# A change to a kernel

A Trainium2 kernel in Tile. Each change is traced through the code before it is run; then its result is given, and at the end why.

## The inputs

From the reference program:

~~~python
D_MODEL = 1024
BATCH = 1
SEQ = 1024
DEPTH = 1
N_ATT_HEADS = 8
HEAD_DIM = 64
ATT_WIDTH = N_ATT_HEADS * HEAD_DIM
Q_BLOCK = 128
CONV_WIDTH = 512
CONV_K = 3
N_GROUPS = 4
EXPERTS_PER_GROUP = 4
N_EXPERTS = N_GROUPS * EXPERTS_PER_GROUP
TOP_K_IN_GROUP = 2
D_EXPERT = 256
PLE_DIM = 256
EPS = 1e-6
NEG_INF = -1e30
PROJ_SIZES = (ATT_WIDTH, ATT_WIDTH, ATT_WIDTH, N_ATT_HEADS,
              CONV_WIDTH, CONV_WIDTH, CONV_WIDTH, D_MODEL, D_MODEL)
PROJ_WIDTH = 3 * ATT_WIDTH + N_ATT_HEADS + 3 * CONV_WIDTH + 2 * D_MODEL
kernel_name = "hybrid_fox_shortconv_hmoe_block"
_drawn_inputs = setup_inputs
def setup_inputs(seed: int = 0) -> dict:
    key = jax.random.key(seed)
    ks = jax.random.split(key, 24)
    L, D = DEPTH, D_MODEL
    f32 = jnp.float32
    def nrm(k, shape, scale):
        return jax.random.normal(k, shape, f32) * scale
    def gain(k, shape):
        return 1.0 + 0.05 * jax.random.normal(k, shape, f32)
    return {
        "x": nrm(ks[0], (BATCH, SEQ, D), 1.0),
        "p": nrm(ks[1], (DEPTH, BATCH, SEQ, PLE_DIM), 1.0),
        "attn_norm_g": gain(ks[2], (L, D)),
        "w_in": nrm(ks[3], (L, D, PROJ_WIDTH), D ** -0.5),
        "b_f": 1.0 + 3.0 * jax.random.uniform(ks[4], (L, N_ATT_HEADS), f32),
        "q_norm_g": gain(ks[5], (L, HEAD_DIM)),
        "k_norm_g": gain(ks[6], (L, HEAD_DIM)),
        "conv_w": nrm(ks[7], (L, CONV_K, CONV_WIDTH), CONV_K ** -0.5),
        "w_out_att": nrm(ks[8], (L, ATT_WIDTH, D), ATT_WIDTH ** -0.5),
        "w_out_conv": nrm(ks[9], (L, CONV_WIDTH, D), CONV_WIDTH ** -0.5),
        "w_o": nrm(ks[10], (L, D, D), D ** -0.5),
        "ffn_norm_g": gain(ks[11], (L, D)),
        "w_rg": nrm(ks[12], (L, D, N_GROUPS), D ** -0.5),
        "b_rg": nrm(ks[13], (L, N_GROUPS), 0.01),
        "w_re": nrm(ks[14], (L, D, N_EXPERTS), D ** -0.5),
        "b_re": nrm(ks[15], (L, N_EXPERTS), 0.01),
        "w_gate": nrm(ks[16], (L, N_EXPERTS, D, D_EXPERT), D ** -0.5),
        "w_up": nrm(ks[17], (L, N_EXPERTS, D, D_EXPERT), D ** -0.5),
        "w_down": nrm(ks[18], (L, N_EXPERTS, D_EXPERT, D), D_EXPERT ** -0.5),
        "ple_norm_g": gain(ks[19], (L, D)),
        "w_pg": nrm(ks[20], (L, D, D), D ** -0.5),
        "w_ple": nrm(ks[21], (L, PLE_DIM, D), PLE_DIM ** -0.5),
    }
def setup_inputs(seed=0):
    import zlib
    import numpy as np
    out = dict(_drawn_inputs(seed))
    spreads = {}
    factors = {'q_norm_g': 4.421, 'k_norm_g': 4.69, 'b_rg': 7.815, 'b_re': 7.338, 'ple_norm_g': 6.962}
    for name, (base, spread) in spreads.items():
        noise = np.random.default_rng([zlib.crc32(name.encode()), seed]).standard_normal(out[name].shape)
        drawn = base * np.exp(spread * noise) if base else spread * noise
        out[name] = __import__('jax').numpy.asarray(drawn.astype(out[name].dtype))
    for name, factor in factors.items():
        out[name] = (out[name] * factor).astype(out[name].dtype)
    return out
~~~

## The kernel

This version passes the check below. Parts that the changes do not touch are left out, as marked.

~~~python
import itertools
from contextlib import ExitStack
import concourse.bass as bass
import concourse.tile as tile
from concourse import mybir
from concourse.bass import ds
from concourse._compat import with_exitstack
F32 = mybir.dt.float32
F32R = mybir.dt.float32r
BF = mybir.dt.bfloat16
FP16 = mybir.dt.float16
I32 = mybir.dt.int32
AF = mybir.ActivationFunctionType
ALU = mybir.AluOpType
AX = mybir.AxisListType
PSUM = bass.MemoryType.PSUM
S = 1024
D = 1024
NT = 8
H = 8
DH = 64
PAIRS = 4
E = 16
C = 176
EPS = 1e-6
WARM = 64
WOJ = (1, 1, 1, 1, 1, 1, 1, 1)
WOEP = (1, 4, 7)
EA = 1
WRAW = 10
OVR = 2
NPL = 3
NPW = 4
FIRST = ('AhB0l1aC23hlDhblx',)
OVE = 8
NQ = 6
NG = 1
NR = 6
GR = ([0, 1], [2], [3])
B0 = C + 64
LAST = 'kAkBaokCDbpkopkkkk'
LEAD = 8
FO = 5
XEV = (0, 1, 0, 1)
XS = 16.0
QS = 4.0
KS = 16.0
GS = 4096.0
HS = 256.0
PS = XS * HS
GPOOL = [6, 7]
POB = 4
MASK = 60000.0
QNB = 2
@with_exitstack
def trunk_layer(ctx: ExitStack, tc: tile.TileContext, x, wq0, wq, wc, wgb, wga, wA, wB, wo, wr,
                we, wpg, wple, pT, vecs, gains, out):
    nc = tc.nc
    def f(ap):
        return ap.bitcast(F32)
    def pool(stack, name, bufs=1, **kw):
        return stack.enter_context(tc.tile_pool(name=name, bufs=bufs, reuse_waits="tile", **kw))
# ... lines 63 to 67 left out
    h2_d = tc.dram_tile([S, 2 * D], FP16, name="h2d")
    mark_d = tc.dram_tile([1, 1], F32, name="mark")
    pl_d = tc.dram_tile([S, D], F32, name="pld")
    JB = C // 128
# ... lines 72 to 75 left out
    vt = const.tile([128, 64], F32, name="vt")
    nc.sync.dma_start(vt, vecs)
    identF = const.tile([128, 128], F32, name="identF")
# ... lines 79 to 81 left out
    identB = const.tile([128, 128], BF, name="identB")
# ... lines 83 to 85 left out
    identH = const.tile([128, 128], FP16, name="identH")
    nc.gpsimd.memset(identH, 1.0)
    nc.gpsimd.affine_select(identH, identH, pattern=[[1, 128]], compare_op=ALU.is_equal, fill=0.0,
                            base=0, channel_multiplier=-1)
    mh = const.tile([128, 1], F32, name="mh")
    nc.vector.memset(mh, -0.5)
    def rsqrt(dst, src, n, parts, bias=EPS, eng=nc.vector):
        eng.tensor_scalar(dst, src, 1.0 / n, bias, op0=ALU.mult, op1=ALU.add)
        nc.gpsimd.tensor_tensor(dst, dst, mh.to_broadcast(parts), op=ALU.pow)
    def split(hi, lo, src, lo_eng=None, scale=None):
        if scale is not None:
            nc.scalar.activation(hi, src, AF.Copy, scale=scale)
            nc.vector.scalar_tensor_tensor(lo, src, scale, hi, op0=ALU.mult, op1=ALU.subtract)
            return
        nc.scalar.activation(hi, src, AF.Copy)
        (lo_eng or nc.vector).tensor_tensor(lo, src, f(hi), op=ALU.subtract)
    def mm3(acc, whi, wlo, xhi, xlo, k, nk):
        nc.tensor.matmul(acc, lhsT=whi, rhs=xhi, start=k == 0, stop=False)
        nc.tensor.matmul(acc, lhsT=whi, rhs=xlo, start=False, stop=False)
        nc.tensor.matmul(acc, lhsT=wlo, rhs=xhi, start=False, stop=k == nk - 1)
    def bank(tag, bufs):
        return ps.tile([128, 512], F32, name=tag, tag=tag, bufs=bufs)
    def acc_bank():
        return bank("acc", 2)
    def tr_bank():
        return bank("tr", 2)
    def s_bank():
        return bank("s", 3)
    def o_bank():
        return bank("o", 1)
    def row_norm(work, xt, gb, ht, xg=None, grow=1.0):
        junk = [s_bank(), s_bank()]
        ss = work.tile([128, 4], F32, name="rn_ss", bufs=2)
# ... lines 119 to 130 left out
    def transpose_split(src, hi, lo, scale=None):
        for g in range(2):
            tr = tr_bank()
            for c in range(4):
                nc.tensor.transpose(tr[:, c * 128:(c + 1) * 128],
                                    src[:, (4 * g + c) * 128:(4 * g + c + 1) * 128], identF)
            t3 = tr.rearrange("p (c t) -> p c t", c=4)
            split(hi[:, 4 * g:4 * g + 4], lo[:, 4 * g:4 * g + 4], t3, scale=scale)
    hstack = ExitStack()
    hp = pool(hstack, "hT")
    hTh = hp.tile([128, 8, S], FP16, name="hTh")
    hTl = hp.tile([128, 8, S], FP16, name="hTl")
    bmh = hp.tile([128, 4, S], FP16, name="bmh")
    bml = hp.tile([128, 4, S], FP16, name="bml")
    astack = ExitStack()
    ap_ = pool(astack, "att", side="right")
    gA = ap_.tile([128, D], F32, name="base", bufs=3)
    cs = ap_.tile([8, S], F32, name="cs")
    mask = ap_.tile([128, 128], FP16, name="mask")
# ... lines 150 to 152 left out
    identM = ap_.tile([128, 128], FP16, name="identM")
    nc.gpsimd.tensor_scalar(identM, identH, MASK, 0.0, op0=ALU.mult, op1=ALU.add)
    gqk = ap_.tile([128, 4, DH], F32, name="gqk")
    def tokens_load(t):
        xt = ap_.tile([128, D], F32, name="P", bufs=4)
        nc.sync.dma_start(xt, x[t * 128:(t + 1) * 128, :])
        return xt
    def tokens_in(t, xt=None):
        if xt is None:
            xt = tokens_load(t)
        if t in GPOOL:
            nc.gpsimd.tensor_tensor(xg := ap_.tile([128, D], F32, name="base", bufs=3), xt, gA, op=ALU.mult)
            row_norm(ap_, xt, None, xg, xg)
            xt = xg
        else:
            row_norm(ap_, xt, gA, xt)
        transpose_split(xt, hTh[:, :, t * 128:(t + 1) * 128], hTl[:, :, t * 128:(t + 1) * 128], XS)
    def wq_raw(p, k):
        if p == 0 and k > 2:
            raw = (ap_.tile([128, S], F32, name="hl", bufs=2) if k < 5 else
                   ap_.tile([128, 2 * S], F32, name="pTr", bufs=3))[:, :392]
        else:
            raw = ap_.tile([128, 392], F32, name="wraw", bufs=3)
        if p == 0:
            nc.sync.dma_start(raw, wq0[:, k, :])
        else:
            nc.gpsimd.dma_start(raw[:, :384], wq[p - 1, :, k, :])
        return raw
    def load_wq(p, raws=None):
        w = 392 if p == 0 else 384
        ws = []
        for k in range(8):
# ... lines 185 to 188 left out
            wh = ap_.tile([128, 392], FP16, name="wqh", bufs=9)
            wl = ap_.tile([128, 392], FP16, name="wql", bufs=9)
# ... lines 191 to 193 left out
    def project(p, t, w, ws, V, fz, KQ):
# ... lines 195 to 203 left out
        sq = ap_.tile([128, 256], F32, name="sq", bufs=2)
        nc.scalar.activation(sq, acc[:, :256], AF.Square)
        ss = ap_.tile([128, 8], F32, name="ss", bufs=2)
        nc.vector.tensor_reduce(ss[:, 0:4], sq.rearrange("p (h d) -> p h d", h=4), axis=AX.X, op=ALU.add)
        rsqrt(ss[:, 4:8], ss[:, 0:4], DH, [128, 4], EPS * PS * PS, nc.gpsimd)
        qn = ap_.tile([128, 4, DH], F32, name="qn", bufs=QNB)
# ... lines 210 to 217 left out
        rows = ap_.tile([128, 2, 3, 2, DH], FP16, name="rows", bufs=2)
# ... lines 219 to 224 left out
    def forget(hf, fz):
        tmp = ap_.tile([128, 5, 4, 8], F32, name="ft", bufs=1)
# ... lines 227 to 237 left out
        tr = tr_bank()
# ... lines 239 to 243 left out
        rows = [ap_.tile([128, S], F32, name="P", bufs=4) for _ in range(2)]
        c0s = ap_.tile([8, 4], F32, name="c0s", bufs=1)
# ... lines 246 to 250 left out
    def chunks(s, i):
        n = 256 * s + 128 * (i + 1)
        return [(c, min(512, n - c)) for c in range(0, n, 512)]
    def attend_s(p, s, hd, KQ):
        n = 256 * (s + 1)
        base = ap_.tile([128, S], F32, name="base", bufs=3)
        nc.gpsimd.dma_start(base[:, :n], brow[s][2 * p + hd:2 * p + hd + 1, :].to_broadcast([128, n]))
        pT_ = ap_.tile([128, 8, 2, 256], FP16, name="pTr", bufs=3)
        st = ap_.tile([128, 5, 2], F32, name="st", bufs=3)
        pts = []
        for i in range(2):
            qt = 2 * s + i
            nk = (qt + 1) * 128
            pt = ap_.tile([128, S], F32, name="P", bufs=4)
# ... lines 265 to 285 left out
        for i in range(2):
            qt = 2 * s + i
            r = st[:, 4, i:i + 1]
            hl = ap_.tile([128, 8, 2, 128], FP16, name="hl", bufs=2)
# ... lines 290 to 295 left out
    def attend_v(p, s, hd, P, V):
# ... lines 297 to 304 left out
        yl = ap_.tile([128, 256], F32, name="sq", bufs=2)
        y = ap_.tile([64, 256], F32, name="yo", bufs=2)
# ... lines 307 to 313 left out
    def block_in(m):
        p, t = blocks[m]
        if t == 0:
            W8[p] = load_wq(p, raw0 if p == 0 else None)
            st8["KQ", p] = ap_.tile([128, 6, S], FP16, name="KQ", bufs=2)
            st8["V", p] = ap_.tile([128, 2, 8, 128], FP16, name="V", bufs=2)
        if p == 0 and t % 4 == 0:
            st8["f", t // 4] = ap_.tile([128, 4, 8], F32, name="fz", bufs=2)
        yield from project(p, t, *W8[p], st8["V", p], st8.get(("f", t // 4)), st8["KQ", p])
    def block_out(m):
        p, t = blocks[m]
        if p == 0 and t % 4 == 3:
            with tc.high_priority(offset=30):
                forget(t // 4, st8["f", t // 4])
        yield 0
    def scores(n):
        p, s, hd = units[n]
        yield from attend_s(p, s, hd, st8["KQ", p])
    def values(n):
        p, s, hd = units[n]
        yield from attend_v(p, s, hd, st8.pop(("P", n)), st8["V", p])
# ... lines 335 to 339 left out
    def fill_load(i):
        if i < len(jobs):
            kind, j = jobs[i]
            FR[i] = ap_.tile([128, 1024], F32, name="fraw", bufs=2)
            nc.gpsimd.dma_start(FR[i], wc[j, "CUB".index(kind)] if kind in "CUB" else (wga if kind == "g" else wgb)[j])
    def fill_split(i):
        if i < len(jobs):
            raw = FR.pop(i)
            wh = ap_.tile([128, 1024], FP16, name="fwh", bufs=2)
            wl = ap_.tile([128, 1024], FP16, name="fwl", bufs=2)
            for h in range(2):
                hs = slice(h * 512, (h + 1) * 512)
                split(wh[:, hs], wl[:, hs], raw[:, hs], scale=HS)
            FW[i] = [t.rearrange("p (k m) -> p k m", k=8) for t in (wh, wl)]
    def fill_done(kind, j, h, a):
        hs = slice(h * 512, (h + 1) * 512)
        if kind == "C" or kind == "g":
            if h == 0:
                conv[kind] = ap_.tile([128, S], F32, name="fg", bufs=3)
# ... lines 359 to 361 left out
        elif kind == "U":
            if h == 0:
                conv["cu"] = ap_.tile([128, S + 2], F32, name="cu", bufs=1)
                nc.gpsimd.memset(conv["cu"][:, 0:2], 0.0)
            cu = conv["cu"]
            nc.vector.scalar_tensor_tensor(cu[:, 2 + h * 512:2 + (h + 1) * 512], a, 1.0 / PS, conv["C"][:, hs],
                                           op0=ALU.mult, op1=ALU.mult)
            if h == 1:
                tt = conv["t"] = ap_.tile([128, S], F32, name="fg", bufs=3)
# ... lines 371 to 381 left out
        halves = [(i, h) for i in range(len(jobs)) for h in range(2)]
# ... lines 383 to 399 left out
    def fill_halves(n):
        if n < 24:
            return 2 if n < 2 else 1
        return (1, 1, 2, 2)[units[n][1]]
# ... lines 404 to 420 left out
    def drain(*gens):
        for g in gens:
            for _ in g:
                pass
    def weave(main, points, fill, total):
        used = 0
        for i in range(points):
            next(main)
            while used < total * (i + 1) / points:
                c = next(fill, None)
                if c is None:
                    break
                used += c
        drain(main, fill)
    order = ExitStack()
    extra = filler()
    for m in range(LEAD):
# ... lines 438 to 443 left out
        if m + 2 + 0 < NT and m + 2 + 0 >= 2:
            if m == 0:
                for i in range(2, 2 + 0):
                    tokens_in(i)
            tokens_in(m + 2 + 0, xs.get(m + 2))
        if m in (5, 6):
            drain(itertools.islice(extra, 8))
        if not True:
            drain(block_in(m))
# ... lines 453 to 455 left out
    for n in range(len(units)):
# ... lines 457 to 462 left out
        if n + LEAD < len(blocks):
            proj = block_in(n + LEAD)
            fills.append(itertools.islice(proj, FO))
            total += 8 * 480
        if n + LEAD - 1 < len(blocks):
            fills.append(block_out(n + LEAD - 1))
        if n + LEAD < len(blocks):
            fills.append(proj)
        fills.append(itertools.islice(extra, 8 * fill_halves(n)))
        total += fill_halves(n) * 8 * 640
        weave(values(n), units[n][1] + 1, itertools.chain(*fills), total)
    order.close()
    drain(extra)
# ... lines 476 to 479 left out
    yh = yp.tile([128, 4, S], FP16, name="yh")
    yl_ = yp.tile([128, 4, S], FP16, name="yl")
# ... lines 482 to 484 left out
    cp = pool(cstack, "conv", side="right")
    pieces = itertools.count()
    def wpiece(src, kn, pl_=None):
        i = next(pieces)
        pl_, n = (cp, 2) if pl_ is None and i % 2 == 0 else (ep, 2)
        raw = pl_.tile([128, 1024], F32, name="wraw", bufs=2 if pl_ is cp else 1)
        nc.sync.dma_start(raw, src)
        wh = pl_.tile([128, 1024], FP16, name="wh", bufs=n)
        wl = pl_.tile([128, 1024], FP16, name="wl", bufs=n)
        split(wh, wl, raw, scale=HS)
        return (wh.rearrange("p (k m) -> p k m", k=kn), wl.rearrange("p (k m) -> p k m", k=kn))
    def gt_(n=5):
        return ep.tile([128, S], F32, name="g", bufs=n)
    def feat_mm(wp, h):
        acc = acc_bank()
        for k in range(8):
            mm3(acc, wp[0][:, k], wp[1][:, k], hTh[:, k, h * 512:(h + 1) * 512],
                hTl[:, k, h * 512:(h + 1) * 512], k, 8)
        return acc
# ... lines 504 to 521 left out
    for p in range(4):
        yr = cp.tile([128, 1024], F32, name="wraw", bufs=2)
# ... lines 524 to 529 left out
    mTh = mp.tile([128, 8, S], FP16, name="mTh")
    mTl = mp.tile([128, 8, S], FP16, name="mTl")
    wp_ = pool(mstack, "wo")
    wos = []
    def wo_in():
        k = len(wos)
        raw = wp_.tile([128, D], F32, name="woraw", bufs=1) if k not in WOEP else ep.tile([128, D], F32, name="wraw", bufs=1)
        nc.sync.dma_start(raw, wo[:, k, :])
        wh = wp_.tile([128, D], FP16, name="woh", bufs=8)
        wl = wp_.tile([128, D], FP16, name="wol", bufs=8)
        split(wh, wl, raw, scale=HS)
        wos.append((wh, wl))
    def merge_in(j):
        if j % 2 == 0:
            wAs.append(wpiece(wA[j // 2], 4, ep))
        ga, gb = gt_(), gt_()
        for t, d in ((ga, sga_d), (gb, cgb_d)):
            nc.sync.dma_start(t, d[j])
        nc.scalar.activation(ga, ga, AF.Sigmoid)
        return ga, gb
    def merge(j, ga, gb):
        wAp = wAs[j // 2]
        jj = slice((j % 2) * 128, (j % 2 + 1) * 128)
        for h in range(2):
            hs = slice(h * 512, (h + 1) * 512)
            a = acc_bank()
            for k in range(4):
                mm3(a, wAp[0][:, k, jj], wAp[1][:, k, jj], yh[:, k, hs], yl_[:, k, hs], k, 4)
            nc.vector.scalar_tensor_tensor(ga[:, hs], a, 1.0 / PS, ga[:, hs], op0=ALU.mult, op1=ALU.mult)
            nc.gpsimd.tensor_tensor(ga[:, hs], ga[:, hs], gb[:, hs], op=ALU.add)
            split(mTh[:, j, hs], mTl[:, j, hs], ga[:, hs], scale=XS)
# ... lines 561 to 574 left out
    x2 = xp.tile([128, NT, D], F32, name="x2")
    lg = xp.tile([128, NT, 20], F32, name="lg")
# ... lines 577 to 579 left out
    wpl = plep.tile([128, 2, D], F32, name="wpl")
# ... lines 581 to 584 left out
    pTs = [pl_.tile([128, 2, n * 128], F32, name=f"pT{n}") for n, pl_ in ((NPL, plp0), (NT - NPL, plep))]
    fstack = ExitStack()
    fp = pool(fstack, "fw", side="right")
    gF = fp.tile([128, D], F32, name="gF")
    nc.sync.dma_start(gF, gains[1:2, :].to_broadcast([128, D]))
    nc.vector.tensor_scalar(gF, gF, XS, None, op0=ALU.mult)
    wrt = fp.tile([128, 8, 20], F32, name="wrt")
    wrf = fp.tile([128, 4, 20], F32, name="wrf")
    wrb = fp.tile([128, 8, 60], BF, name="wrb")
    wrp = fp.tile([128, 8, 2, 20], FP16, name="wrp")
# ... lines 595 to 602 left out
    def out_proj(t, h, mid=None):
        tok = slice(t * 128, (t + 1) * 128)
        hs = slice(h * 512, (h + 1) * 512)
        a = acc_bank()
        for k in range(8):
            if k == 5 and mid:
                mid()
            wh, wl = wos[k]
            nc.tensor.matmul(a, lhsT=mTh[:, k, tok], rhs=wh[:, hs], start=k == 0, stop=False)
            nc.tensor.matmul(a, lhsT=mTl[:, k, tok], rhs=wh[:, hs], start=False, stop=False)
            nc.tensor.matmul(a, lhsT=mTh[:, k, tok], rhs=wl[:, hs], start=False, stop=k == 7)
        nc.vector.scalar_tensor_tensor(x2[:, t, hs], a, 1.0 / PS, x2[:, t, hs], op0=ALU.mult, op1=ALU.add)
    def norm2(t):
        h2 = fp.tile([128, D], F32, name="h2", bufs=1)
        rs = row_norm(fp, x2[:, t], gF, h2)
        hs = fp.tile([128, 2, D], FP16, name="h2s", bufs=2)
        nc.scalar.activation(hs[:, 0], h2, AF.Copy)
        nc.vector.tensor_tensor(hs[:, 1], h2, hs[:, 0], op=ALU.subtract)
        nc.scalar.dma_start(h2_d[t * 128:(t + 1) * 128, :], hs.rearrange("p a d -> p (a d)"))
        hT2 = fp.tile([128, 2, 8, 128], FP16, name="hT2", bufs=2)
        nc.sync.dma_start_transpose(hT2.rearrange("p a k t -> p (a k) t"), hs.rearrange("p a d -> p (a d)"))
        return hT2
    def router_rows(t, hT2):
        rb = o_bank()
        for k in range(8):
            nc.tensor.matmul(rb[:, :40], lhsT=hT2[:, 0, k], rhs=wrp[:, k].rearrange("p a e -> p (a e)"), start=k == 0,
                             stop=False)
            nc.tensor.matmul(rb[:, :20], lhsT=hT2[:, 1, k], rhs=wrp[:, k, 0], start=False, stop=k == 7)
        sm = fp.tile([128, 20], F32, name="sm", bufs=2)
        nc.vector.tensor_reduce(sm, rb[:, :40].rearrange("p (w e) -> p e w", e=20), axis=AX.X, op=ALU.add)
        nc.vector.scalar_tensor_tensor(lg[:, t], sm, 1.0 / PS, vt[:, 14:34], op0=ALU.mult, op1=ALU.add)
    def pieces(src, parts, rest, eng, extra):
        nc.scalar.activation(parts[0], src, AF.Copy)
        nc.vector.tensor_tensor(rest, src, parts[0], op=ALU.subtract)
        if extra:
            extra()
        nc.scalar.activation(parts[1], rest, AF.Copy)
        eng.tensor_tensor(parts[2], rest, parts[1], op=ALU.subtract)
    def x2_t(t, g, fast=False, extra=None):
        xT = [fp.tile([128, 512], BF, name=f"x2T{i}", bufs=1) for i in range(3)]
        rest = fp.tile([128, 512], F32, name="rest", bufs=1)
        tr = tr_bank()
        for c in range(4):
            nc.tensor.transpose(tr[:, c * 128:(c + 1) * 128], x2[:, t, (4 * g + c) * 128:(4 * g + c + 1) * 128], identF)
        pieces(tr, xT, rest, nc.vector if fast else nc.gpsimd, extra)
        return xT
    def router_mm(t, xT, rs):
        rb = o_bank()
        nb = sum(len(p) == 3 for p in xT)
        for k in range(8):
            kk = slice((k % 4) * 128, (k % 4 + 1) * 128)
            if len(xT[k // 4]) == 1:
                nc.tensor.matmul(rb[:, 60:80], lhsT=xT[1][0][:, kk], rhs=wrf[:, k - 4], start=k == 4, stop=k == 7)
                continue
            for i in range(3):
                nc.tensor.matmul(rb[:, :60], lhsT=xT[k // 4][i][:, kk], rhs=wrb[:, k], start=k == 0 and i == 0,
                                 stop=k == 4 * nb - 1 and i == 2)
        sm = fp.tile([128, 20], F32, name="sm", bufs=2)
        nc.vector.tensor_reduce(sm, rb[:, :100 - 20 * nb].rearrange("p (w e) -> p e w", e=20), axis=AX.X, op=ALU.add)
        nc.vector.scalar_tensor_tensor(lg[:, t], sm, rs, vt[:, 14:34], op0=ALU.mult, op1=ALU.add)
    def gt(name, shape, dt=F32):
        return gp.tile([128] + shape, dt, name=name)
    def bc(ap, shape):
        return ap.to_broadcast([128] + shape)
    V_ = nc.vector
# ... lines 668 to 689 left out
    NM = 16 * -(-C // 128)
# ... lines 691 to 693 left out
    CUTS = (0, 4, 6, NT)
# ... lines 695 to 700 left out
    def slot_table(tb, new, n, a, b, last):
        w = b - a
        for c in range(2):
            for t in range(w):
                A = new([128], FP16)
                B = new([n], FP16)
                V_.tensor_scalar(A, lane, jlo[:, c, a + t:a + t + 1], None, op0=ALU.is_equal)
                V_.tensor_scalar(B, lane[:, :n], slot[:, c, a + t:a + t + 1], tokid[:, a + t:a + t + 1],
                                 op0=ALU.is_equal, op1=ALU.mult)
                nc.tensor.matmul(tb[:, :n], lhsT=A, rhs=B, start=c == 0 and t == 0 and a == 0,
                                 stop=last and c == 1 and t == w - 1)
    def place(ts, hi):
        V_.scalar_tensor_tensor(jlo[:, :, ts], hi, -128.0, rank[:, :, ts], op0=ALU.mult, op1=ALU.add)
        V_.scalar_tensor_tensor(slot[:, :, ts], hi, float(E), eid[:, :, ts], op0=ALU.mult, op1=ALU.add)
    def route(a, b, tb):
        n = b - a
        ts = slice(a, b)
        def tmp(name, shape, dt=F32):
            return rt.tile([128] + shape, dt, name=f"{name}{n}")
        x = lg[:, ts].rearrange("p t (s e) -> p (t s) e", e=4)
        G = tmp("G", [5 * n, 4, 4], BF)
        Q = tmp("Q", [5 * n, 4, 4], BF)
        xj, xi = bc(x[:, :, None, :], [5 * n, 4, 4]), bc(x[:, :, :, None], [5 * n, 4, 4])
        V_.tensor_tensor(Q, xj, xi, op=ALU.is_equal)
        V_.tensor_tensor(G, xj, xi, op=ALU.is_gt)
        V_.tensor_tensor(Q, Q, bc(low[:, None], [5 * n, 4, 4]), op=ALU.mult)
        V_.tensor_tensor(G, G, Q, op=ALU.add)
        cr = tmp("cr", [5 * n * 4])
        V_.tensor_reduce(cr, G.rearrange("p s i j -> p (s i) j"), axis=AX.X, op=ALU.add)
        R = tmp("R", [2, n, 5, 4], BF)
        V_.tensor_tensor(R.rearrange("p c t s e -> p c (t s e)"), bc(cr[:, None], [2, 20 * n]),
                         bc(both[:, :, None], [2, 20 * n]), op=ALU.is_equal)
        OH = tmp("OH", [2, n, 4, 4], BF)
# ... lines 734 to 762 left out
        slot_table(tb, lambda sh, dt: rt.tile([128] + sh, dt, name=f"oh{sh[0]}", bufs=4), NM,
# ... lines 764 to 767 left out
        V_.tensor_reduce(gm, gl, axis=AX.X, op=ALU.max)
# ... lines 769 to 772 left out
        V_.tensor_reduce(gv, ge, axis=AX.X, op=ALU.add)
# ... lines 774 to 777 left out
        V_.tensor_reduce(v, w, axis=AX.X, op=ALU.add)
# ... lines 779 to 782 left out
        V_.tensor_scalar(den, ed, 1.0, None, op0=ALU.add)
# ... lines 784 to 793 left out
    for t in range(NT - 1):
# ... lines 795 to 803 left out
        if t in CUTS[1:3]:
            i = CUTS.index(t)
            for _ in route(CUTS[i - 1], t, tb):
                pass
    def ple_mm(t, h, get=acc_bank):
        a = get()
        pTt, i = (pTs[0], t) if t < NPL else (pTs[1], t - NPL)
        for k in range(2):
            nc.tensor.matmul(a, lhsT=pTt[:, k, i * 128:(i + 1) * 128],
                             rhs=wpl[:, k, h * 512:(h + 1) * 512], start=k == 0, stop=k == 1)
        return a
    def ple_out(t, po):
        nc.scalar.dma_start(pl_d[t * 128:(t + 1) * 128, :], po)
    T = NT - 1
    ET = mybir.EngineType
# ... lines 819 to 822 left out
    ss = fp.tile([128, 4], F32, name="rn_ss", bufs=2)
    nc.scalar.activation(sq[0], x2[:, T, :512], AF.Square, accum_out=ss[:, 0:1])
    last = [x2_t(T, 0, True)]
    h2 = fp.tile([128, D], F32, name="h2", bufs=1)
    nc.gpsimd.tensor_tensor(h2[:, :512], x2[:, T, :512], gF[:, :512], op=ALU.mult)
    out_proj(T, 1)
    tr = tr_bank()
    for c in range(4):
        nc.tensor.transpose(tr[:, c * 128:(c + 1) * 128], x2[:, T, (4 + c) * 128:(5 + c) * 128], identF)
    xf = wp_.tile([128, D], F32, name="woraw", bufs=1)[:, :512]
    nc.scalar.activation(xf[:, :256], tr[:, :256], AF.Copy)
    V_.tensor_copy(xf[:, 256:], tr[:, 256:])
    nc.scalar.activation(sq[1], x2[:, T, 512:], AF.Square, accum_out=ss[:, 1:2])
    last.append([xf])
# ... lines 837 to 842 left out
    h2T = plep.tile([128, 2, D], FP16, name="h2T")
    nc.scalar.activation(h2T[:, 0], h2, AF.Copy, scale=ss[:, 3:4])
    nc.sync.dma_start(h2_d[T * 128:, 0:D], h2T[:, 0])
    V_.scalar_tensor_tensor(h2T[:, 1], h2, ss[:, 3:4], h2T[:, 0], op0=ALU.mult, op1=ALU.subtract)
    nc.sync.dma_start(h2_d[T * 128:, D:], h2T[:, 1])
    fstack.close()
    mstack.close()
    ring = (pool(ctx, "wring"), WRAW, 14, 14)
    def ring_tile(name, i):
        return ring[0].tile([128, 1024], F32 if i == 1 else FP16, name=name, bufs=ring[i])
    def wring(src, gain=None):
        raw = ring_tile("wraw", 1)
        nc.sync.dma_start(raw, src)
        wh = ring_tile("wh", 2)
        wl = ring_tile("wl", 3)
        split(wh, wl, raw, scale=HS if gain is None else gain)
        return wh, wl
    po = [ring_tile("wraw", 1) for _ in range(NPW)]
    def evac(t, h, a):
        nc.scalar.activation(po[t][:, h * 512:(h + 1) * 512], a, AF.Copy)
        if h:
            ple_out(t, po[t])
    evac(0, 0, p00)
    third = route(CUTS[2], NT, tb)
    next(third)
    w0 = []
    def gate_hi(ws, src):
        i = len(ws)
        raw = ring_tile("wraw", 1)
        nc.sync.dma_start(raw, src(i))
        wh = ring_tile("wh", 2)
        wl = ring_tile("wl", 3)
        nc.scalar.activation(wh, raw, AF.Copy, scale=HS)
        ws.append((wh, wl, raw))
    def gate_lo(w):
        wh, wl, raw = w
        V_.scalar_tensor_tensor(wl, raw, HS, wh, op0=ALU.mult, op1=ALU.subtract)
    def w0_hi():
        gate_hi(w0, lambda i: we[0, :, i * 1024:(i + 1) * 1024])
    def w0_lo(i):
        gate_lo(w0[i])
    def ple_at(t, h, get):
        if t < NPL:
            evac(t, h, ple_mm(t, h, get))
    ple_at(0, 1, acc_bank)
    next(third)
    ple_at(1, 0, tr_bank)
    w0_hi()
    next(third)
    ple_at(1, 1, tr_bank)
    w0_hi()
    tk = V_.tensor_copy(toki, tb[:, :NM])
# ... lines 895 to 902 left out
    pstack.close()
    xstack = ExitStack()
    xq = pool(xstack, "moe", side="right")
    NB = (4, 2)
    gpg = plep.tile([128, 8], F32, name="gpg")
    V_.tensor_scalar(gpg, vt[:, 56:64], HS, None, op0=ALU.mult)
    tails = [xq.tile([128, 2 * D], FP16, name=f"xtail{i}") for i in range(2)]
    for tl in tails:
        nc.gpsimd.memset(tl.bitcast(F32), 0.0)
    turns = itertools.cycle(tails)
    def expert_in(n, idx):
        tiles = [(0, 128)] if n <= 128 else [(0, 128), (128, n - 128)]
        xg = []
        for b, (o, r) in enumerate(tiles):
            xt = next(turns) if b else xq.tile([128, 2 * D], FP16, name="xg", bufs=NB[0])
            nc.gpsimd.indirect_dma_start(out=xt[:r], out_offset=None, in_=h2_d,
                                         in_offset=bass.IndirectOffsetOnAxis(ap=idx[b][:r], axis=0))
            xg.append(xt)
        return tiles, xg
    def expert_t(n, tiles, xg, xT=None, groups=range(4)):
        if xT is None:
            xT = xq.tile([128, 8, 2, C], FP16, name="xT", bufs=NB[1])
        for g in groups:
            tr = tr_bank().bitcast(FP16)
            t4 = tr.rearrange("p (c h t) -> p c h t", c=2, h=2)
            for b, (o, r) in enumerate(tiles):
                for c in range(2):
                    for h in range(2):
                        at = h * D + (2 * g + c) * 128
                        nc.tensor.transpose(t4[:, c, h, o:o + 128], xg[b][:, at:at + 128], identH)
            x4 = xT[:, 2 * g:2 * g + 2, :, :n]
            if XEV[g]:
                V_.tensor_copy(x4, t4[:, :, :, :n])
            else:
                nc.scalar.activation(x4, t4[:, :, :, :n], AF.Copy)
        return xT
    def gate_up(src):
        ws = []
        for i in range(4):
            gate_hi(ws, src)
            gate_lo(ws[i])
        return ws
    def expert_half(n, xT, ws, ft, u):
        w = ws[2 * ft + u]
        wh, wl = [t.rearrange("p (k m) -> p k m", k=8) for t in w[:2]]
        a = acc_bank() if u == 0 else bank("s", 3)
        for k in range(8):
            nc.tensor.matmul(a[:, :n], lhsT=wh[:, k], rhs=xT[:, k, 0, :n], start=k == 0, stop=False)
            nc.tensor.matmul(a[:, :n], lhsT=wh[:, k], rhs=xT[:, k, 1, :n], start=False, stop=False)
        for k in range(8):
            nc.tensor.matmul(a[:, :n], lhsT=wl[:, k], rhs=xT[:, k, 0, :n], start=False, stop=k == 7)
        return a
    hids, done = [], []
    def expert_act(n, ga, up):
        sg = xq.tile([128, C], F32, name="sg", bufs=2)
        nc.scalar.activation(sg[:, :n], ga[:, :n], AF.Sigmoid, scale=1.0 / PS)
        V_.scalar_tensor_tensor(sg[:, :n], ga[:, :n], 1.0 / PS, sg[:, :n], op0=ALU.mult, op1=ALU.mult)
        V_.scalar_tensor_tensor(sg[:, :n], up[:, :n], XS / PS, sg[:, :n], op0=ALU.mult, op1=ALU.mult)
        hq = xq.tile([128, B0 + 128], FP16, name="hq", bufs=4)
        nc.scalar.activation(hq[:, :n], sg[:, :n], AF.Copy)
        hids.append(V_.tensor_tensor(hq[:, B0:], sg[:, :128], hq[:, :128], op=ALU.subtract))
        if n > 128:
            nc.gpsimd.memset(hq[:, n:192], 0.0)
            V_.tensor_tensor(hq[:, 192:B0], sg[:, 128:n], hq[:, 128:n], op=ALU.subtract)
        return hq
    def expert_hid(n, xT, ws, ft):
        return expert_act(n, *[expert_half(n, xT, ws, ft, u) for u in range(2)])
    def expert_out(b, o, r, hid, wd, ydst, via=None):
        yt = xq.tile([128, D], F32, name="xg", bufs=NB[0]) if via else xq.tile([128, D], F32, name="yt", bufs=NB[1])
        for h in range(2):
            hs = slice(h * 512, (h + 1) * 512)
            a = bank("s", 3)
            for k in range(2):
                hq = hid[k]
                wh, wl = wd[k]
                if b:
                    def both():
                        nc.tensor.matmul(a[:B0 - 128], lhsT=hq[:, 128:B0], rhs=wh[:, hs], start=k == 0, stop=k == 1)
                    if k == 0:
                        both()
                    nc.tensor.matmul(a[:r], lhsT=hq[:, 128:128 + r], rhs=wl[:, hs], start=False, stop=False)
                    if k:
                        both()
                    continue
                nc.tensor.matmul(a, lhsT=hq[:, :128], rhs=wh[:, hs], start=k == 0, stop=False)
                nc.tensor.matmul(a, lhsT=hq[:, B0:], rhs=wh[:, hs], start=False, stop=False)
                nc.tensor.matmul(a, lhsT=hq[:, :128], rhs=wl[:, hs], start=False, stop=k == 1)
            if b:
                nc.scalar.activation(yt[64:64 + r, hs], a[64:64 + r], AF.Copy, scale=1.0 / PS)
                done.append(V_.scalar_tensor_tensor(yt[:r, hs], a[:r], 1.0 / PS, yt[64:64 + r, hs], op0=ALU.mult, op1=ALU.add))
            elif h:
                nc.scalar.activation(yt[:, hs], a, AF.Copy, scale=1.0 / PS)
            else:
                V_.tensor_scalar(yt[:, hs], a, 1.0 / PS, None, op0=ALU.mult)
        (via or nc.scalar).dma_start(ydst(b, r), yt[:r])
    def down_w(src):
        return [wring(src(4)), wring(src(5))]
    def idx_of(e):
        return [toki[:, e:e + 1], toki[:, E + e:E + e + 1]]
    def we_src(e):
        return lambda i: we[e, :, i * 1024:(i + 1) * 1024]
    xin = {e: expert_in(C, idx_of(e)) for e in range(2)}
    ws = w0
    xTs = {0: expert_t(C, *xin[0], None, [0])}
    w0_lo(3)
    expert_t(C, *xin[0], xTs[0], [1])
    a3 = ple_mm(3, 1, s_bank)
    expert_t(C, *xin[0], xTs[0], [2, 3])
    evac(3, 1, a3)
    mark = nc.sync.dma_start(mark_d, xin[0][1][1][0:1, 0:2].bitcast(F32))
    with tc.issue_after(mark.ins):
        wd = down_w(we_src(0))
    window.close()
    with tc.issue_after(tk.ins):
        next(third)
        cnt = gt("cnt", [4])
        sl7 = gt("sl7", [2 * NT])
# ... lines 1020 to 1023 left out
        cnt1 = gp.tile([1, 4], F32, name="cnt1")
        V_.tensor_reduce(cnt1[:, 0:1], cT[:1, :128], axis=AX.X, op=ALU.max)
        over = gp.tile([1, 1], I32, name="over")
        V_.tensor_scalar(over, cnt1[:, 0:1], float(C), None, op0=ALU.is_ge)
    def put(e):
        return lambda b, r: Y_d[e * C + b * 128:e * C + b * 128 + r, :]
# ... lines 1030 to 1034 left out
    lows = iter([(e, i) for e in (1, 2) for i in range(4)])
    for e, seq in enumerate(FIRST):
        with tc.issue_after(mark.ins):
            halves, acts, nx = {}, [], None
            xT = xTs.pop(e)
            for c in seq:
                if c in "ABCD":
                    i = "ABCD".index(c)
                    halves[c] = expert_half(C, xT, allw[e], i // 2, i % 2)
                elif c in "0123":
                    nx = expert_t(C, *xin[e + 1], nx, [int(c)])
                elif c == "h":
                    we_, i = next(his)
                    gate_hi(allw[we_], we_src(we_))
                elif c == "l":
                    we_, i = next(lows)
                    gate_lo(allw[we_][i])
                elif c == "w":
                    wds[e] = wds.get(e, []) + [wring(we_src(e)(4 + len(wds.get(e, []))))]
                elif c == "x":
                    xin[e + 2] = expert_in(C, idx_of(e + 2))
                elif c in "op":
                    expert_out("op".index(c), *prev[0]["op".index(c)], *prev[1:])
                else:
                    acts.append(expert_act(C, *[halves[k] for k in ("AB", "CD")[len(acts)]]))
            xTs[e + 1] = nx
            prev = (xin.pop(e)[0], acts, wds[e], put(e))
    e0 = len(FIRST)
    order.close()
    order.enter_context(tc.manual_schedule(engines={ET.PE}))
    for e in range(e0, E - 1):
# ... lines 1066 to 1068 left out
        with ExitStack() as held:
            if e < 3:
                held.enter_context(tc.issue_after(mark.ins))
            if e < E:
# ... lines 1073 to 1080 left out
                            gate_lo(ws[i])
                wd = down_w(we_src(e))
                if e + 2 < E:
                    xin[e + 2] = expert_in(C, idx_of(e + 2))
                xT, nx = xTs.pop(e), None
                hid = [expert_hid(C, xT, ws, 0)]
                if e + 1 < E:
                    nx = expert_t(C, *xin[e + 1], None, GR[0])
            if prev:
                expert_out(0, *prev[0][0], *prev[1:])
            if e < E:
                g1 = expert_half(C, xT, ws, 1, 0)
                if nx:
                    expert_t(C, *xin[e + 1], nx, GR[1])
                u1 = expert_half(C, xT, ws, 1, 1)
                hid.append(expert_act(C, g1, u1))
                if nx:
                    xTs[e + 1] = expert_t(C, *xin[e + 1], nx, GR[2])
            if prev:
                expert_out(1, *prev[0][1], *prev[1:])
            if e < E:
                prev = (xin.pop(e)[0], hid, wd, put(e))
    wps = []
    ws = gate_up(we_src(E - 1))
    wd = down_w(we_src(E - 1))
    xT = xTs.pop(E - 1)
    order.close()
    order.enter_context(tc.manual_schedule(engines={ET.PE, ET.Activation, ET.DVE}))
    own, halves, acts = xin[E - 1][0], {}, []
    for c in LAST:
        if c in "ABCD":
            i = "ABCD".index(c)
            halves[c] = expert_half(C, xT, ws, i // 2, i % 2)
        elif c == "k":
            k = len(wps)
            wps.append(wring(wpg[:, k, :], gain=gpg[:, k:k + 1]))
        elif c in "op":
            expert_out("op".index(c), *prev[0]["op".index(c)], *prev[1:], via=nc.sync if prev[0] is own else nc.gpsimd)
            if c == "p":
                prev = (own, acts, wd, put(E - 1))
        else:
            acts.append(expert_act(C, *[halves[k] for k in ("AB", "CD")[len(acts)]]))
    pos = [ring_tile("wraw", 1) for _ in range(NPW, NT)]
    def ple_late(i, get):
        t, h = NPW + i // 2, i % 2
        a = ple_mm(t, h, get)
        nc.scalar.activation(pos[t - NPW][:, h * 512:(h + 1) * 512], a, AF.Copy)
    def mix(t, tile_):
        for c in range(2):
            yg = tile_()
            got = nc.gpsimd.indirect_dma_start(out=yg, out_offset=None, in_=Y_d,
                                               in_offset=bass.IndirectOffsetOnAxis(ap=loci[:, c, t:t + 1], axis=0))
            V_.scalar_tensor_tensor(x2[:, t], yg, gate_m[:, c, t:t + 1], x2[:, t], op0=ALU.mult, op1=ALU.add)
        return got
    for i in range(NQ):
        ple_late(i, acc_bank if i % 4 < 2 else tr_bank)
    for t in range(NG):
        mix(t, lambda: xq.tile([128, D], F32, name="xg", bufs=NB[0]))
    order.close()
    xstack.close()
    NB = (2, 1)
    xq = pool(xstack, "over", side="right")
    ring = (xq, 2, OVR, OVR)
    with tc.If(ov > 0):
        tball = xq.tile([128, 128], I32, name="tball")
        thr = xq.tile([128, 7], F32, name="thr")
        nc.gpsimd.iota(thr, pattern=[[128, 7]], base=128, channel_multiplier=0, allow_small_or_imprecise_dtypes=True)
        cmp = xq.tile([128, 2 * NT, 7], F32, name="cmp")
        V_.tensor_tensor(cmp, bc(rank.rearrange("p c t -> p (c t)")[:, :, None], [2 * NT, 7]),
                         bc(thr[:, None, :], [2 * NT, 7]), op=ALU.is_ge)
        jhi = xq.tile([128, 2, NT], F32, name="jhi")
# ... lines 1152 to 1154 left out
        slot_table(tb2, lambda sh, dt: xq.tile([128] + sh, dt, name="xg", bufs=NB[0]), 128, 0, NT, True)
        V_.tensor_copy(tball, tb2[:, :128])
        with tc.For_i(JB * E, 8 * E, E) as jb:
            with tc.For_i(0, E) as ev:
                ix = xq.tile([128, 1], I32, name="ix")
                V_.tensor_copy(ix, tball[:, ds(jb + ev, 1)])
                def src(i):
                    return we[ds(ev, 1), :, i * 1024:(i + 1) * 1024].rearrange("a p m -> (a p) m")
                tl, xg = expert_in(128, [ix])
                xT = expert_t(128, tl, xg)
                ws, hid = [], []
                for ft in range(2):
                    for _ in range(2):
                        gate_hi(ws, src)
                        gate_lo(ws[-1])
                    hid.append(expert_hid(128, xT, ws, ft))
                expert_out(0, 0, 128, hid, down_w(src), lambda b, r: Yo_d[ds((jb + ev - JB * E) * 128, 128), :])
        ro = xq.tile([128, 2, NT], F32, name="ro")
        go = xq.tile([128, 2, NT], F32, name="go")
        lo_ = xq.tile([128, 2, NT], I32, name="lo_")
        V_.scalar_tensor_tensor(go, rank, float(C), gate.rearrange("p t c -> p c t"), op0=ALU.is_ge, op1=ALU.mult)
        V_.tensor_scalar(ro, jhi, float(JB), float(-JB), op0=ALU.max, op1=ALU.add)
        V_.scalar_tensor_tensor(ro, ro, float(E), eid, op0=ALU.mult, op1=ALU.add)
        V_.scalar_tensor_tensor(ro, ro, 128.0, jlo, op0=ALU.mult, op1=ALU.add)
        V_.tensor_copy(lo_, ro)
        for t in range(NT):
            for c in range(2):
                yg = xq.tile([128, D], F32, name="xg", bufs=NB[0])
                nc.gpsimd.indirect_dma_start(out=yg, out_offset=None, in_=Yo_d,
                                             in_offset=bass.IndirectOffsetOnAxis(ap=lo_[:, c, t:t + 1], axis=0))
                V_.scalar_tensor_tensor(x2[:, t], yg, go[:, c, t:t + 1], x2[:, t], op0=ALU.mult, op1=ALU.add)
    xstack.close()
    ip = pool(ctx, "fin", side="right")
    def combine(t):
        if t >= NG:
            got = mix(t, lambda: ip.tile([128, D], F32, name="yg", bufs=4))
        if t >= NPW:
            return pos[t - NPW]
        plt = ip.tile([128, D], F32, name="plt", bufs=2)
        with ExitStack() as held:
            if t >= NG:
                held.enter_context(tc.issue_after(got.ins))
            nc.gpsimd.dma_start(plt, pl_d[t * 128:(t + 1) * 128, :])
        return plt
    def turn(t):
        xh = ip.tile([128, 8, 128], FP16, name="xh", bufs=2)
        xl = ip.tile([128, 8, 128], FP16, name="xl", bufs=2)
        transpose_split(x2[:, t], xh, xl, 1.0)
        return xh, xl, row_norm(ip, x2[:, t], None, None, grow=HS)
    def final(t, plt, xh, xl, rs, mid):
        tok = slice(t * 128, (t + 1) * 128)
        ot = ip.tile([128, D], F32, name="ot", bufs=3)
        edges = (0, 512, 1024) if t < NT - 1 else (0, 512, 768, 1024)
        for lo, hi in zip(edges, edges[1:]):
# ... lines 1209 to 1220 left out
            if lo == 0:
                nx = mid()
        if t < NT - 1:
            nc.scalar.dma_start(out[0, tok, :], ot)
        return nx
    order.enter_context(tc.manual_schedule(engines={ET.PE}))
    with tc.high_priority():
# ... lines 1228 to 1239 left out
def layouts(i):
# ... lines 1241 to 1243 left out
    def kmaj(w):
        return w.reshape(w.shape[0] // 128, 128, w.shape[1]).transpose(1, 0, 2)
    w_in = kmaj(a["w_in"][0])
    q, k, v, fl, B_, C_, u_, ga, gb = np.split(w_in, [512, 1024, 1536, 1544, 2056, 2568, 3080, 4104], axis=2)
    def pair(p):
        s = slice(p * 128, (p + 1) * 128)
        return [q[:, :, s], k[:, :, s], v[:, :, s]]
    def chunks(w, n):
        m = w.shape[2] // n
        return np.stack([w[:, :, j * m:(j + 1) * m].reshape(128, -1) for j in range(n)])
# ... lines 1254 to 1272 left out
    vecs[:, 0] = np.tile(a["q_norm_g"][0], 2)
    vecs[:, 1] = np.tile(a["k_norm_g"][0], 2)
# ... lines 1275 to 1286 left out
    o["gains"][2, :256] = np.concatenate([np.tile(a["q_norm_g"][0], 2), np.tile(a["k_norm_g"][0], 2)])
    return {n: ac(z) for n, z in o.items()}
_ORDER = ["x", "wq0", "wq", "wc", "wgb", "wga", "wA", "wB", "wo", "wr", "we", "wpg", "wple", "pT", "vecs", "gains"]
def kernel(**inputs):
# ... lines 1291 to 1297 left out
    for name in _ORDER:
        a = laid[name]
        arrays[f"in_{name}_dram"] = a
        args.append(nc.dram_tensor(f"in_{name}_dram", a.shape, _mybir.dt.from_np(a.dtype), kind="ExternalInput").ap())
    args.append(nc.dram_tensor("out_0_dram", (1, 1024, 1024), _mybir.dt.float32, kind="ExternalOutput").ap())
# ... lines 1303 to 1307 left out
~~~

## The check

Each version is built for the chip and then run in the instruction-level simulator with its race detector on. The run must end, and the outputs must be finite and agree with the reference within bounds. A version can fail by a data race, a semaphore race, a deadlock, NaN or inf, wrong values, a read of memory that it has not written, or a refusal by the build. The simulator fills memory that was never written with NaN and refuses most reads of bytes that still belong to an earlier tile. Tile gives a tile its slot at its first write; tiles of one tag take their slots in the order in which the code first writes them, while other ready work may be reordered; a deadlock over slots is found when the kernel is built.

## Change 1, to the kernel above

~~~diff
--- before.py
+++ after.py
@@ -903,38 +903,49 @@
     pstack.close()
     xstack = ExitStack()
     xq = pool(xstack, "moe", side="right")
-    NB = (4, 2)
+    NB = (4, 3)
     gpg = plep.tile([128, 8], F32, name="gpg")
     V_.tensor_scalar(gpg, vt[:, 56:64], HS, None, op0=ALU.mult)
     tails = [xq.tile([128, 2 * D], FP16, name=f"xtail{i}") for i in range(2)]
     for tl in tails:
         nc.gpsimd.memset(tl.bitcast(F32), 0.0)
-    turns = itertools.cycle(tails)
-    def expert_in(n, idx):
+    def expert_in(n, idx, e=0):
         tiles = [(0, 128)] if n <= 128 else [(0, 128), (128, n - 128)]
         xg = []
         for b, (o, r) in enumerate(tiles):
-            xt = next(turns) if b else xq.tile([128, 2 * D], FP16, name="xg", bufs=NB[0])
-            nc.gpsimd.indirect_dma_start(out=xt[:r], out_offset=None, in_=h2_d,
+            xt = tails[e // 2 % 2] if b else xq.tile([128, 2 * D], FP16, name="xg", bufs=NB[0])
+            at = 64 * (e % 2) if b else 0
+            nc.gpsimd.indirect_dma_start(out=xt[at:at + r], out_offset=None, in_=h2_d,
                                          in_offset=bass.IndirectOffsetOnAxis(ap=idx[b][:r], axis=0))
             xg.append(xt)
         return tiles, xg
+    def expert_xT():
+        return xq.tile([128, 8, 2, C], FP16, name="xT", bufs=NB[1])
+    def tails_t(e, xa, xb):
+        for g in range(2):
+            tr = tr_bank().bitcast(FP16)
+            t4 = tr.rearrange("p (c h t) -> p c h t", c=4, h=2)
+            for c in range(4):
+                for h in range(2):
+                    at = h * D + (4 * g + c) * 128
+                    nc.tensor.transpose(t4[:, c, h], tails[e // 2 % 2][:, at:at + 128], identH)
+            nc.scalar.activation(xa[:, 4 * g:4 * g + 4, :, 128:], t4[:, :, :, :C - 128], AF.Copy)
+            V_.tensor_copy(xb[:, 4 * g:4 * g + 4, :, 128:], t4[:, :, :, 64:C - 64])
     def expert_t(n, tiles, xg, xT=None, groups=range(4)):
         if xT is None:
-            xT = xq.tile([128, 8, 2, C], FP16, name="xT", bufs=NB[1])
+            xT = expert_xT()
         for g in groups:
             tr = tr_bank().bitcast(FP16)
-            t4 = tr.rearrange("p (c h t) -> p c h t", c=2, h=2)
-            for b, (o, r) in enumerate(tiles):
-                for c in range(2):
-                    for h in range(2):
-                        at = h * D + (2 * g + c) * 128
-                        nc.tensor.transpose(t4[:, c, h, o:o + 128], xg[b][:, at:at + 128], identH)
-            x4 = xT[:, 2 * g:2 * g + 2, :, :n]
+            t4 = tr.rearrange("p (c h t) -> p c h t", c=2, h=2)[:, :, :, :128]
+            for c in range(2):
+                for h in range(2):
+                    at = h * D + (2 * g + c) * 128
+                    nc.tensor.transpose(t4[:, c, h], xg[0][:, at:at + 128], identH)
+            x4 = xT[:, 2 * g:2 * g + 2, :, :128]
             if XEV[g]:
-                V_.tensor_copy(x4, t4[:, :, :, :n])
+                V_.tensor_copy(x4, t4)
             else:
-                nc.scalar.activation(x4, t4[:, :, :, :n], AF.Copy)
+                nc.scalar.activation(x4, t4, AF.Copy)
         return xT
     def gate_up(src):
         ws = []
@@ -968,7 +979,7 @@
     def expert_hid(n, xT, ws, ft):
         return expert_act(n, *[expert_half(n, xT, ws, ft, u) for u in range(2)])
     def expert_out(b, o, r, hid, wd, ydst, via=None):
-        yt = xq.tile([128, D], F32, name="xg", bufs=NB[0]) if via else xq.tile([128, D], F32, name="yt", bufs=NB[1])
+        yt = xq.tile([128, D], F32, name="xg", bufs=NB[0]) if via else xq.tile([128, D], F32, name="yt", bufs=2)
         for h in range(2):
             hs = slice(h * 512, (h + 1) * 512)
             a = bank("s", 3)
@@ -1001,13 +1012,15 @@
         return [toki[:, e:e + 1], toki[:, E + e:E + e + 1]]
     def we_src(e):
         return lambda i: we[e, :, i * 1024:(i + 1) * 1024]
-    xin = {e: expert_in(C, idx_of(e)) for e in range(2)}
+    xin = {e: expert_in(C, idx_of(e), e) for e in range(2)}
     ws = w0
     xTs = {0: expert_t(C, *xin[0], None, [0])}
     w0_lo(3)
     expert_t(C, *xin[0], xTs[0], [1])
     a3 = ple_mm(3, 1, s_bank)
     expert_t(C, *xin[0], xTs[0], [2, 3])
+    xTs[1] = expert_xT()
+    tails_t(0, xTs[0], xTs[1])
     evac(3, 1, a3)
     mark = nc.sync.dma_start(mark_d, xin[0][1][1][0:1, 0:2].bitcast(F32))
     with tc.issue_after(mark.ins):
@@ -1035,7 +1048,7 @@
     lows = iter([(e, i) for e in (1, 2) for i in range(4)])
     for e, seq in enumerate(FIRST):
         with tc.issue_after(mark.ins):
-            halves, acts, nx = {}, [], None
+            halves, acts, nx = {}, [], xTs[e + 1]
             xT = xTs.pop(e)
             for c in seq:
                 if c in "ABCD":
@@ -1052,7 +1065,7 @@
                 elif c == "w":
                     wds[e] = wds.get(e, []) + [wring(we_src(e)(4 + len(wds.get(e, []))))]
                 elif c == "x":
-                    xin[e + 2] = expert_in(C, idx_of(e + 2))
+                    xin[e + 2] = expert_in(C, idx_of(e + 2), e + 2)
                 elif c in "op":
                     expert_out("op".index(c), *prev[0]["op".index(c)], *prev[1:])
                 else:
@@ -1081,11 +1094,11 @@
                             gate_lo(ws[i])
                 wd = down_w(we_src(e))
                 if e + 2 < E:
-                    xin[e + 2] = expert_in(C, idx_of(e + 2))
-                xT, nx = xTs.pop(e), None
+                    xin[e + 2] = expert_in(C, idx_of(e + 2), e + 2)
+                xT, nx = xTs.pop(e), xTs.get(e + 1)
                 hid = [expert_hid(C, xT, ws, 0)]
                 if e + 1 < E:
-                    nx = expert_t(C, *xin[e + 1], None, GR[0])
+                    nx = expert_t(C, *xin[e + 1], nx, GR[0])
             if prev:
                 expert_out(0, *prev[0][0], *prev[1:])
             if e < E:
@@ -1096,6 +1109,9 @@
                 hid.append(expert_act(C, g1, u1))
                 if nx:
                     xTs[e + 1] = expert_t(C, *xin[e + 1], nx, GR[2])
+                    if e % 2:
+                        xTs[e + 2] = expert_xT()
+                        tails_t(e + 1, xTs[e + 1], xTs[e + 2])
             if prev:
                 expert_out(1, *prev[0][1], *prev[1:])
             if e < E:
~~~

### Trace

1. The diff, hunk by hunk.
   - `NB = (4, 3)`: tag `xT` gets three slots in pool `moe`.
   - `expert_in` drops `turns`. Tail gathers go to `tails[e // 2 % 2]`, partitions 0:48 (even e) or 64:112 (odd e).
   - `expert_xT` is new. `tails_t` is also new: two `tr` banks, eight transposes each, then one ScalarE and one VectorE copy into columns 128:176 of two xT tiles.
   - `expert_t` only moves columns 0:128.
   - `yt` takes `bufs=2` as a literal.
   - Start-up: xTs[1] is created early and `tails_t(0, ...)` is added before `evac(3,1,a3)`.
   - `FIRST` loop: `nx` starts as xTs[e+1], and `x` passes e+2.
   - Main loop: `nx` comes from `xTs.get(e + 1)`. On odd e, `tails_t(e+1, ...)` follows GR[2].

2. Shapes in `tails_t`. `tr_bank()` is 512 fp32, which bitcasts to 1024 FP16. With c=4, h=2 this leaves t=128, so `t4[:, c, h]` is 128 wide and eight of them fill exactly 2 KiB. The source column is `h*D + (4g+c)*128`; the largest is 1024+7*128=1920, ending at 2048, the tile width. Destination `xa[:, 4g:4g+4, :, 128:]` is [128,4,2,48], matching `:C - 128` = 48. For xb, `64:C - 64` is 64:112, also 48. The PE column index equals the tail's partition, so 0:48 is the even expert and 64:112 the odd one. Each FP16 transpose run has even length and an aligned start, the form in which the Trainium skill's PSUM page says elements land at their own addresses.

3. Do ScalarE and VectorE collide on that bank? Both read one `tr` tile. The PSUM page makes even two reads in one bank and quadrant an error, but Tile orders same-bank accesses by two engines within a tensor. The passing code relies on that ordering where `xf[:, :256]` and `xf[:, 256:]` are taken from one `tr`. Both outputs are SBUF FP16, so the narrow PSUM write rule does not apply.

4. Is every transposed row of a tail written? The memset over `tl.bitcast(F32)` covers all 128 partitions and 4096 bytes. Gathers replace only 0:48 and 64:112, so 48:64 and 112:128 stay zero. No NaN enters the identity matmul.

5. Trip by trip, who fills each xT?
   - Start: xin[0], xin[1] gather into `tails[0]` at 0 and 64. xT0 gets its heads from groups 0 to 3; `tails_t(0)` fills both tails. FIRST's "0", "1", "2", "3" fill the xT1 heads in the tile already held, and `xTs[1] = nx`. `x` gathers expert 2 into `tails[1]`, rows 0:48.
   - e=1: xin[3] goes to `tails[1]` rows 64:112. pop(1) succeeds and get(2) is None, so xT2 is made in `expert_t`. GR covers groups 0 to 3. Then xTs[3] is created and `tails_t(2)` reads `tails[1]`, with both gathers earlier in program order.
   - e=2: xin[4] writes `tails[0]`. get(3) returns the tile and the heads are filled. No tails call.
   - e=3: xin[5], new xT4, `tails_t(4)` reads index 4//2%2=0. Correct.
   - e=13: xin[15] goes to 15//2%2=1, rows 64:112; `tails_t(14)` also reads index 1. e=14 fills xT15 heads. `xTs.pop(E - 1)` finds it.
   Every expert therefore has all 176 columns before `expert_half` reads them.

6. Could a gather overwrite an unread tail? Gather 4 overwrites `tails[0]` at e=2, after `tails_t(0)` in program order. Gather 6 overwrites `tails[1]` at e=4, after `tails_t(2)` at e=1. These are tracked write-after-read pairs on persistent tiles. The `mark` DMA reads `tails[0]` row 0, written by expert 0's gather, and gather 4 follows it in the same tracked way.

7. Slots of `xT`. First writes run xT0, xT1, xT2, xT3 and onward in code order. xT3's first write is the VectorE copy in `tails_t(2)`; it takes xT0's slot, last read by half D in FIRST. xT4 takes xT1's, whose last reader is `u1` of e=1. xT5, first written at the end of e=3, takes xT2's, finished at e=2. At the end of e=1 the live set is {1,2,3}, with 1 already consumed. No waiting cycle appears with PE in manual order. `tr` keeps two slots, each emptied by copies that need nothing later on PE. During the first call one `s` bank is held by a3, while `tails_t` uses only `tr`.

8. Is the gather with output at 64 and indices at partitions 0:48 legal? The index operand `idx[b][:r]` is unchanged, with 48 rows against 48 output rows. The DMA page has SWDGE descriptors computed by the Q7 cores, with SOC addresses for each side; it gives no common-start rule for indices and data. The index bytes come from `toki`, as before, and each output row stays within its tile row. The remaining doubt is small.

9. Overflow path. `expert_in(128, [ix])` has one tile and never touches the closed pool's tails. `expert_t` copies 128 columns, and `expert_hid(128, ...)` reads 128. `NB` is (2, 1) there, so `xT` has one slot as before; `yt` grows by 4096 bytes in `over`. Main tags: xg 8192, xT 5632, yt 8192, sg 1408, hq 2944, wraw 8192, wh and wl 8192, about 42 KiB, under `moe` below.

10. Space in `moe`: xg 16384, xT 3*5632=16896, yt 8192, sg 1408, hq 2944, tails 8192, total 54016 bytes. Beside it: ring 98304, x2 32768, lg 640, constants 1312, wpl 8192, pT5 5120, h2T 4096, gpg 32. That makes 204480 against about 212,800, leaving about 8,300 for the routing tiles and `plp0` if still open. Those pool lines are left out, so the total cannot be closed. The growth is 5632 bytes and a refusal remains possible, though visible routing tiles (G4 and Q4 640 each, oh about 1280) are small.

11. Weighing. No name is lost: the printed uses of `turns` all go with it. The riskiest new access is `xb[...] = t4[:, :, :, 64:C - 64]`. It is closed by `at = 64 * (e % 2) if b else 0` together with the gather of e+2 placed before `tails_t(e+1, ...)` on odd e. The forecast is a pass, with an SBUF refusal as the main remaining risk.

Verdict before the run: it passes the check (chance of passing: 82 in 100).

### Result

The version passed the check.

## Why change 1 passed

A near version read memory that it had not written, or went out of bounds:

~~~text
RuntimeError: Attempt to read data for sbuf tensor xT_7728 (id: 992) accessed memory that's potentially conflicting with
  - xT_7156 (line 923, id: 921)
~~~

From that version to this one:

~~~diff
--- before.py
+++ after.py
@@ -1099,5 +1099,5 @@
                 hid = [expert_hid(C, xT, ws, 0)]
                 if e + 1 < E:
-                    nx = expert_t(C, *xin[e + 1], None, GR[0])
+                    nx = expert_t(C, *xin[e + 1], nx, GR[0])
             if prev:
                 expert_out(0, *prev[0][0], *prev[1:])
~~~

The easiest place to break was the handover of an odd expert's tile. `tails_t(e + 1, xTs[e + 1], xTs[e + 2])` at odd e writes only columns 128:176 of `xTs[e + 2]`. One trip later `expert_t` must put columns 0:128 into that same tile, because `expert_half` reads `:n`, all 176.

The lines that keep it right are `xT, nx = xTs.pop(e), xTs.get(e + 1)` and `nx = expert_t(C, *xin[e + 1], nx, GR[0])`.

The near version passes `None` there. At e=2 `expert_t` then allocates a fresh tile, fills columns 0:128 only, and `xTs[e + 1]` is overwritten with it; the tails stay in the abandoned tile. With three slots the fresh tile is the fifth written and reuses the second tile's slot. Its columns 128:176 still belong to that earlier tile, which is the refusal: `xT_7728` read where `xT_7156` may conflict. The message does not name the experts; expert 3 reading expert 1's bytes is likely. Odd e is unaffected, since `get` returns `None` there anyway. The rule comes from the check's statement and the message.

The tail data is also sound: gathers at `at = 64 * (e % 2) if b else 0` match the two column ranges `:C - 128` and `64:C - 64`.

The trace in hindsight. The forecast was right. Step 5 decided it: "get(3) returns the tile and the heads are filled" is exactly what the near version undoes. Step 11 ranked the `xb` tail write as riskiest; the near run broke at the other half of the same tile's filling, which step 5 had covered. Recounted: 5632 bytes per `xT`, 54016 for `moe`, about 8,300 left. The pass settles two doubts for the build and simulator: step 10's space total, which rested on left-out pool lines, and step 8's gather to partition 64 with indices from partition 0, which rested partly on the lack of a stated rule. The chip was not run.

To carry over. When a tile's columns are filled by two helpers in different loop trips, follow the tile object itself from the first partial write to the read, on both parities, and check that no helper allocates a replacement on the way.
